# A change to a kernel

A Trainium2 kernel in raw Bass. Each change is traced through the code before it is run; then its result is given, and at the end why.

## The inputs

From the reference program:

~~~python
D_MODEL = 1024
BATCH = 1
SEQ = 1024
DEPTH = 1
DEC_BATCH = 8
DEC_SEQ = 8
PAST_LEN = 8192
PAGE_SIZE = 128
N_BRANCH = 4
W_BR = D_MODEL // 2
POOL_WINDOWS = (2, 4, 8, 16)
N_POOL_GROUPS = 4
POOL_GW = W_BR // N_POOL_GROUPS
POOL_PREV = max(POOL_WINDOWS) - 1
SCONV_K = 3
CCONV_K = 31
CHUNK = 128
N_SGU_GROUPS = 4
SGU_GW = W_BR // N_SGU_GROUPS
N_MEM = 256
N_XHEADS = 4
XHEAD_DIM = D_MODEL // N_XHEADS
D_FF = 4 * D_MODEL
EPS = 1e-6
SPLIT_POINTS = (W_BR, 2 * W_BR, 3 * W_BR, 4 * W_BR, 6 * W_BR, 8 * W_BR)
PROJ_W = 8 * W_BR + N_BRANCH * D_MODEL
kernel_name = 'gated_parallel_pool_conv_sgu_conformer_decoder_step'
~~~

The reference program's inputs, by name, type and shape:

~~~text
x_prompt: float32 [1, 1024, 1024]
x_sample: float32 [8, 8, 1024]
state_pool: float32 [1, 8, 15, 512]
state_sconv: float32 [1, 8, 2, 512]
state_cconv: float32 [1, 8, 30, 512]
cache_mem_k: float32 [1, 8, 256, 4, 256]
cache_mem_v: float32 [1, 8, 256, 4, 256]
mem_prompt: float32 [1, 256, 1024]
norm_mix_g: float32 [1, 1024]
w_in: float32 [1, 1024, 8192]
pool_w: float32 [1, 4, 128, 128]
pool_scale: float32 [1, 512]
sconv_w: float32 [1, 3, 512]
sgu_ln_g: float32 [1, 512]
sgu_ln_b: float32 [1, 512]
sgu_w: float32 [1, 4, 128, 128]
sgu_b: float32 [1, 4, 128]
cconv_w: float32 [1, 31, 512]
cconv_b: float32 [1, 512]
cconv_ln_g: float32 [1, 512]
cconv_ln_b: float32 [1, 512]
w_branch: float32 [1, 4, 512, 1024]
b_gate: float32 [1, 4, 1024]
w_mix_out: float32 [1, 1024, 1024]
norm_x_g: float32 [1, 1024]
norm_mem_g: float32 [1, 1024]
w_xq: float32 [1, 1024, 1024]
w_xk: float32 [1, 1024, 1024]
w_xv: float32 [1, 1024, 1024]
w_xo: float32 [1, 1024, 1024]
norm_ffn_g: float32 [1, 1024]
w_ff1: float32 [1, 1024, 4096]
w_ff2: float32 [1, 4096, 1024]
norm_f_g: float32 [1024]
~~~

## The kernel

This version passes the check below. Parts that the changes do not touch are left out, as marked.

~~~python
from contextlib import ExitStack
import concourse.bass as bass
from concourse import mybir
F32 = mybir.dt.float32
F32R = mybir.dt.float32r
ALU = mybir.AluOpType
ACT = mybir.ActivationFunctionType
AX_X = mybir.AxisListType.X
P = 128
D_MODEL = 1024
SEQ = 1024
DEC_B, DEC_L = 8, 8
N_SAMPLE = DEC_B * DEC_L
T = SEQ + N_SAMPLE
W_BR = 512
KT = D_MODEL // P
CT = W_BR // P
# ... lines 18 to 23 left out
POOL_H, SCONV_H, CCONV_H = 15, 2, 30
SCONV_K, CCONV_K = 3, 31
TOK_TILES = [(i * P, min(P, T - i * P)) for i in range(9)]
CW = 364
CHUNKS = [(0, CW), (CW, CW), (2 * CW, T - 2 * CW)]
TAIL = SEQ - 2 * CW
VA_CCW, VA_SCW, VA_PSC, VA_CCB, VA_LNG, VA_LNB, VA_SLG, VA_SLB, VA_N = 0, 31, 34, 35, 36, 37, 38, 39, 40
VB_MIX, VB_X, VB_FFN, VB_MEM, VB_GATE, VB_N = 0, 2, 4, 6, 8, 16
TILE = T * 4
REGION = KT * TILE
EXT_D = CCONV_H + SEQ + DEC_B * (CCONV_H + DEC_L)
EXT_A = POOL_H + SEQ + DEC_B * (POOL_H + DEC_L)
EXT_B = SCONV_H + SEQ + DEC_B * (SCONV_H + DEC_L)
IN_A, IN_BH, IN_BB, IN_BC, IN_CU, IN_CV, IN_DA, IN_DB, IN_G = 0, 4, 8, 12, 16, 20, 24, 28, 32
BRANCHES = [2, 0, 1, 3]
PHASE1 = ([("D", 0), ("D", 1)] + [("CV", g) for g in range(4)] +
          [("D", 2), ("K", 0), ("K", 1), ("D", 3), ("K", 2), ("D", 4), ("K", 3), ("D", 5), ("K", 4),
           ("D", 6), ("K", 5), ("D", 7), ("K", 6), ("K", 7)])
# ... lines 42 to 52 left out
N_OF = {step: N_P0 + 9 + n for n, step in enumerate(step for step in PHASE1 if step[0] != "K")}
N_CU = N_P0 + 9 + len(N_OF)
# ... lines 55 to 82 left out
assert sum(TAPS_D.values()) + sum(sum(t) for t in TAPS_CU) + sum(TAPS_A + TAPS_B) == CT * CCONV_K
# ... lines 84 to 94 left out
def _build(nc, a, o, scratch, ctx):
    base = nc.sbuf_base + (-nc.sbuf_base) % 32
    def at(name, shape, offset, dt=F32):
        return nc.alloc_sbuf_tensor_at(name, shape, dt, offset=base + offset)
    def S(name):
        return ctx.enter_context(nc.semaphore(name))
# ... lines 101 to 104 left out
    o_c = o_t + 3 * TILE
# ... lines 106 to 108 left out
    tmp = [at(f"tmp{i}", [P, T], o_t + i * TILE) for i in range(3)]
    ident = at("ident", [P, P], o_c)
    vec_b = at("vec_b", [P, VB_N * 4], o_c + 512)
    ones = at("ones", [P, 1], o_c + 768)
    assert o_c + 800 <= nc.sbuf_usable_end - base
    h_hi = at("h_hi", [P, KT, T], Q[0], F32R)
    h_lo = at("h_lo", [P, KT, T], Q[1], F32R)
    x_res = at("x_res", [P, KT, T], Q[0])
    xs_hi = at("xs_hi", [P, KT, T], Q[1], F32R)
    xs_lo = at("xs_lo", [P, KT, T], Q[2], F32R)
    merged = at("merged", [P, KT, T], Q[4])
    br_hi = [at(f"br_hi{i}", [P, CT, T], Q[3 - i], F32R) for i in range(2)]
    br_lo = [at(f"br_lo{i}", [P, CT, T], Q[3 - i] + CT * TILE, F32R) for i in range(2)]
    mv_hi = at("mv_hi", [P, KT, T], Q[3], F32R)
    mv_lo = at("mv_lo", [P, KT, T], Q[4], F32R)
    slots_d = at("slots_d", [P, 5, EXT_D], R1)
    xn = at("xn", [P, 2, 1024], R1)
    fbuf = at("fbuf", [P, 2, 1024], R1 + 8192)
    ws_raw = at("ws_raw", [P, HEADS, P], R1 + 16384)
    bd_raw = at("bd_raw", [N_SAMPLE, HEADS, N_SAMPLE], R1 + 18432)
    cc_raw = at("cc_raw", [120, 2, W_BR], R1 + 19456)
    pl_raw = at("pl_raw", [120, W_BR], R1 + 23552)
    oA = R1 + 27200
    xring = at("xring", [P, 4, 1024], oA)
    ext_a = at("ext_a", [P, 2, EXT_A], oA)
    sums = at("sums", [P, 2, EXT_A], oA + 9792)
    pooled = at("pooled", [P, T], oA + 19584)
    mem_hi = at("mem_hi", [P, KT, N_MEM], oA + 16384, F32R)
    mem_lo = at("mem_lo", [P, KT, N_MEM], oA + 24576, F32R)
    kv_out = at("kv_out", [P, MT, W_BR], oA + 12288)
    tail_d = at("tail_d", [N_SAMPLE, 2, W_BR], oA + 8192)
    tail_a = at("tail_a", [N_SAMPLE, 2, W_BR], oA + 23936)
    tail_b = at("tail_b", [N_SAMPLE, 2, W_BR], oA)
    v_out = at("v_out", [N_SAMPLE, W_BR], oA)
    oV = R1 + 59968
    v_tok = at("v_tok", [P, 9, W_BR], oV)
    b_h = at("b_h", [P, T], Q[4])
    ext_b = at("ext_b", [P, EXT_B], Q[4] + TILE)
# ... lines 147 to 152 stand in the diff
    st_pool = at("st_pool", [P, CT, 120], oK + 3072)
    st_sc = at("st_sc", [P, CT, 16], oK + 4992)
    vec_a = at("vec_a", [P, VA_N * 4], oK + 5248)
    pool_wt = at("pool_wt", [P, CT, P], oK + 5888)
    small = at("small", [P, 128], oK + 7936)
    assert oK + 8448 <= 5 * REGION
    sc_raw = at("sc_raw", [16, W_BR], o_t)
    vec_raw = at("vec_raw", [VA_N + VB_N, W_BR], o_t + 2048)
    ln_g = at("ln_g", [P, W_BR], o_t)
    ln_b = at("ln_b", [P, W_BR], o_t + 2048)
    bias_s = at("bias_s", [P, HEADS, P], o_t + TILE)
    tailbuf = at("tailbuf", [P, CT, CCONV_H + N_SAMPLE], o_t + TILE + 2048)
    ss = small[:, 0:11]
    bn = small[:, 16:70].rearrange("p (t s) -> p t s", t=9)
    bn_mv = small[:, 72:90].rearrange("p (t s) -> p t s", t=9)
    v_rstd = small[:, 91:100]
    inv_cnt = small[:, 104:119]
    kvring = at("kvring", [P, 4, MT * D_MODEL], Q[1])
    kt_hi = at("kt_hi", [P, KT, N_MEM], Q[1] + 32768, F32R)
    kt_lo = at("kt_lo", [P, KT, N_MEM], Q[1] + 40960, F32R)
    kt_s = at("kt_s", [P, 2, KT, N_MEM], Q[1] + 32768)
    v_hi = at("v_hi", [P, MT, D_MODEL], Q[1] + 49152, F32R)
    v_lo = at("v_lo", [P, MT, D_MODEL], Q[1] + 57344, F32R)
    ptm = at("ptm", [P, DEC_B, 2 * HEADS * N_SAMPLE], Q[1] + 49152)
    p_s = at("p_s", [N_SAMPLE, D_MODEL], Q[1] + 65536)
    pt_hi = [at(f"pt_hi{i}", [P, MT, 512], (o_t + TILE, Q[1])[i], F32R) for i in range(2)]
    pt_lo = [at(f"pt_lo{i}", [P, MT, 512], (o_t + 2 * TILE, Q[1] + 4096)[i], F32R) for i in range(2)]
    qm = [at(f"qm{i}", [P, KT * N_SAMPLE], o_t + TILE + (i // 2) * TILE + (i % 2) * 2048) for i in range(4)]
    probs = at("probs", [P, 4, N_MEM], o_t)
    sm = at("sm", [P, 60], o_t + 4096)
    y_tok = at("y_tok", [P, 9, D_MODEL], Q[1])
    gf = at("gf", [P, D_MODEL], Q[1] + 36864)
    junk = at("junk", [P, 2, D_MODEL], Q[1] + 40960)
    fst = at("fst", [P, 3, 9], Q[1] + 49152)
    PS = ctx.enter_context(nc.psum_tensor("PS", [P, 8, 512], F32))
    def pset(n):
        k = (n + (N_XO if n >= N_XO else 0)) % 2
        return PS[:, 3 * k:3 * k + 3, :]
    def accumulated(n, sems):
        return sems[n % 2], n // 2 + 1
    def y_bank(G):
        return PS[:, 6 + G, :] if G < 2 else pset(N_FF + 62)[:, 0, :]
    def flat(ap):
        return ap.rearrange("p a b -> p (a b)")
    def spans(ap):
        return [ap[:, 0:2 * CW].rearrange("p (c n) -> p c n", c=2), ap[:, 2 * CW:T]]
    def pspans(n):
        s = pset(n)
        return [s[:, 0:2, 0:CW], s[:, 2, 0:T - 2 * CW]]
    def pieces(ap):
        return [ap[:, 0:2 * CW].rearrange("p (c n) -> p c n", c=2), ap[:, 2 * CW:SEQ],
                ap[:, SEQ:T].rearrange("p (b l) -> p b l", b=DEC_B)]
    def ppieces(n):
        s = pset(n)
        return [s[:, 0:2, 0:CW], s[:, 2, 0:TAIL],
                s[:, 2, TAIL:TAIL + N_SAMPLE].rearrange("p (b l) -> p b l", b=DEC_B)]
    def epieces(ext, head):
        return [ext[:, head:head + 2 * CW].rearrange("p (c n) -> p c n", c=2), ext[:, head + 2 * CW:head + SEQ],
                eseq(ext, head, head)]
# ... lines 212 to 220 stand in the diff
    drained = [S("acc0_drained"), S("acc1_drained")]
# ... lines 222 to 227 stand in the diff
    def split_done(z, half=1):
        if Z_LANES <= z < S_GATE:
            return lane_split, z - Z_LANES + 1
        return w_split, 2 * pooled_slabs(z) + half + 1
    act_step, dve_step, pool_step = S("act_step"), S("dve_step"), S("pool_step")
    ident_ready, ones_ready, zeros_ready = S("ident_ready"), S("ones_ready"), S("zeros_ready")
    x_in = [S(f"x_in{i}") for i in range(4)]
    setup_in, maps_in, vec_in, bd_in, ws_masked = (S("setup_in"), S("maps_in"), S("vec_in"), S("bd_in"),
                                                    S("ws_masked"))
    sq_done, var_done, std_done, xn_ready = S("sq_done"), S("var_done"), S("std_done"), S("xn_ready")
    hhi_done, hlo_done = S("hhi_done"), S("hlo_done")
    late_in = S("late_in")
    outs = [S("ring_out0"), S("ring_out1")]
    ring_full = S("ring_full")
    state_out = S("state_out")
    v_var, v_std, v_norm = S("v_var"), S("v_std"), S("v_norm")
    v_rows_ready = S("v_rows_ready")
    sgu_out, conv_done = S("sgu_out"), S("conv_done")
    tails_ready, pool_in_ready = S("tails_ready"), S("pool_in_ready")
    kv_stored = S("kv_stored")
    dn_sum, dn_mean, dn_sq, dn_acc, dn_var, dn_std, dn_y, dn_out = (
        S("dn_sum"), S("dn_mean"), S("dn_sq"), S("dn_acc"), S("dn_var"), S("dn_std"), S("dn_y"), S("dn_out"))
    stage_in, br_hi_done, br_lo_done = S("stage_in"), S("br_hi_done"), S("br_lo_done")
    gated, mv_hi_done, mv_lo_done = S("gated"), S("mv_hi_done"), S("mv_lo_done")
    xres_in = [S(f"xres_in{i}") for i in range(4)]
    scaled, xs_hi_done, xs_lo_done, res_sq, sumsq = (
        S("scaled"), S("xs_hi_done"), S("xs_lo_done"), S("res_sq"), S("sumsq"))
    r_var, r_std, r_ready = S("r_var"), S("r_std"), S("r_ready")
    xs_used = S("xs_used")
    kv_in = [S(f"kv_in{i}") for i in range(4)]
    at_t, at_kh, at_kl, at_vh, at_vl = S("at_t"), S("at_kh"), S("at_kl"), S("at_vh"), S("at_vl")
    ks_a, ks_d, hid_hi = S("ks_a"), S("ks_d"), S("hid_hi")
    sc_ready, mx_ready, e_ready, rs_ready, p_ready, pt_ready, pt_hi_done, pt_lo_done, pv_ready, o_hi, o_lo = (
        S("sc_ready"), S("mx_ready"), S("e_ready"), S("rs_ready"), S("p_ready"), S("pt_ready"), S("pt_hi_done"),
        S("pt_lo_done"), S("pv_ready"), S("o_hi"), S("o_lo"))
# ... lines 263 to 309 left out
    def _(sp):
        def slab(z, src, i=None, per=0, kts=KT):
# ... lines 312 to 316 left out
            dst = w_raw[:, z % 2, :].rearrange("p (k n) -> p k n", k=kts)
            sp.dma_start(dst, src).then_inc(w_in_dram[z % 2], 16)
# ... lines 319 to 328 left out
        def load(dst, src, sem=setup_in):
            sp.dma_start(dst, src, allow_slow_non_contiguous=True).then_inc(sem, 16)
# ... lines 331 to 348 left out
        load(bias_s[:, :, :], a["sgu_b"][0].unsqueeze(0).broadcast_to([P, HEADS, P]), maps_in)
# ... lines 350 to 356 left out
        for ct in range(CT):
# ... lines 358 to 361 left out
        for ct in range(CT):
            slab(S_A + ct, w_in[:, :, (IN_A + ct) * P:(IN_A + ct + 1) * P])
        for ct in range(CT):
# ... lines 365 to 397 left out
        def kv_load(n):
            if n < 2:
                src = kv_dram[n]
            else:
                name = "cache_mem_k" if n < 10 else "cache_mem_v"
                src = a[name][0, (n - 2) % 8].rearrange("m h d -> m (h d)")
            sp.dma_start(kvring[:, n % 4, :].rearrange("p (m d) -> p m d", m=MT),
                         src.rearrange("(m p) d -> p m d", p=P)).then_inc(kv_in[n % 4], 16)
# ... lines 406 to 431 left out
        sp.dma_start(gf[:, :], a["norm_f_g"].unsqueeze(0).broadcast_to([P, D_MODEL])).then_inc(gf_in, 16)
        square(S_FF + 56, w_ff2[3], 2, 8)
        for t, (t0, tw) in enumerate(TOK_TILES):
            sp.wait_ge(y_ready, t + 1)
            dst = o["y_prompt"][0][t0:t0 + tw, :] if t < 8 else o["y_sample"].rearrange("b l d -> (b l) d")
            sp.dma_start(dst, y_tok[0:tw, t, :]).then_inc(y_out[t % 4], 16)
# ... lines 438 to 440 left out
    def _(pool):
# ... lines 442 to 444 left out
        nc.gpsimd.affine_select(out=ident[:, :], in_=ident[:, :], compare_op=ALU.not_equal, fill=1.0, base=0,
                                pattern=[[-1, P]], channel_multiplier=1).then_inc(ident_ready, 1)
        chain.link(nc.gpsimd.memset(bd_raw[:, :, :], 0.0))
        pool.wait_ge(pool_step, 2)
        for b in range(DEC_B):
            pool.dma_start(bd_raw[8 * b:8 * b + 8, :, 8 * b:8 * b + 8],
                           a["sgu_w"][0, :, 0:8, 0:8].rearrange("g t s -> t g s"),
                           allow_slow_non_contiguous=True).then_inc(bd_in, 16)
        def split(z, i=None):
            pool.wait_ge(w_in_dram[z % 2], 16 * (z // 2 + 1) if i is None else i * 16 + 16 * (z // 2 + 1))
            if i is not None:
                pool.wait_ge(w_begun, i * 2 + z)
            for half in range(2):
                cols = slice(512 * half, 512 * half + 512)
                nc.gpsimd.tensor_tensor(w_hi[:, z % 2, cols], w_raw[:, z % 2, cols],
                                        ones[:, 0:1].broadcast_to([P, 512]), ALU.mult).then_inc(w_hi_done, 1)
                count = 2 * pooled_slabs(z) + half + 1
                pool.wait_ge(w_hi_done, count if i is None else i * 4 + count)
                nc.gpsimd.tensor_tensor(w_lo[:, z % 2, cols], w_raw[:, z % 2, cols],
                                        w_hi[:, z % 2, cols].bitcast(F32), ALU.subtract).then_inc(w_split, 1)
        split(0)
        pool.wait_ge(bd_in, 16 * DEC_B)
        pool.wait_ge(setup_in, SETUP)
        nc.gpsimd.affine_select(out=ws_raw[:, :, :], in_=ws_raw[:, :, :], compare_op=ALU.is_ge, fill=0.0, base=0,
                                pattern=[[0, HEADS], [-1, P]], channel_multiplier=1).then_inc(ws_masked, 1)
        nc.gpsimd.affine_select(out=bd_raw[:, :, :], in_=bd_raw[:, :, :], compare_op=ALU.is_ge, fill=0.0, base=0,
                                pattern=[[0, HEADS], [-1, N_SAMPLE]], channel_multiplier=1).then_inc(ws_masked, 1)
        for t in range(11):
            pool.wait_ge(hhi_done, t + 1)
            pool.wait_ge(*scaled_tile(t))
            hi, lo = hsplit(t)
            fb = fbuf[:, t % 2, 0:KT * x_height(t)].rearrange("p (k n) -> p k n", k=KT)
            nc.gpsimd.tensor_tensor(lo, fb, hi.bitcast(F32), ALU.subtract).then_inc(hlo_done, 1)
            if t == 8:
                split(1)
# ... lines 480 to 485 stand in the diff
        pool.wait_ge(kv_in[1], 16)
        pool.wait_ge(ready[(N_Q + 7) % 2], (N_Q + 7) // 2 + 1)
        nc.gpsimd.tensor_tensor(flat(v_hi[:, :, :]), kvring[:, 1, :], ones[:, 0:1].broadcast_to([P, MT * D_MODEL]),
                                ALU.mult).then_inc(at_vh, 1)
        pool.wait_ge(at_vh, 1)
        nc.gpsimd.tensor_tensor(flat(v_lo[:, :, :]), kvring[:, 1, :], flat(v_hi[:, :, :]).bitcast(F32),
                                ALU.subtract).then_inc(at_vl, 1)
        pool.wait_ge(pv_ready, 14)
        for r in range(4):
            ins = nc.gpsimd.memset(qm[r][:, :], 0.0)
        ins.then_inc(qm_zero, 1)
        pool.wait_ge(pv_ready, 16)
        nc.gpsimd.memset(ptm[:, :, :], 0.0).then_inc(ptm_zero, 1)
        with pool.Fori(0, (S_END - S_XO) // 2) as i:
            for j in range(2):
                split(S_XO + j, i)
    @block.tensor
    def _(pe):
        tr = nc.tensor.transpose
        mmul = nc.tensor.matmul
        def take(n, i=None, per=0):
            if i is None:
                if n >= 2:
                    pe.wait_ge(drained[n % 2], n // 2)
            else:
                pe.wait_ge(drained[n % 2], i * (per // 2) + n // 2)
        def take_aux(name):
            if AUX[name] > 0:
                pe.wait_ge(aux_drained, AUX[name])
        def terms(slot, ofs, r_hi, r_lo):
            wh, wl = w_hi[:, slot, ofs:ofs + P], w_lo[:, slot, ofs:ofs + P]
            return ((wh, r_hi), (wh, r_lo), (wl, r_hi))
        def wait_half(z, half, i=None, per_z=0):
            sem, count = split_done(z, half)
            pe.wait_ge(sem, count if i is None else i * (2 * per_z) + count)
        def product(n, z, r_hi, r_lo, i=None, per_n=0, per_z=0, kts=KT, ofs=None, wait_slab=True, arrive=None,
                    between=None, signal=True, used=None):
            take(n, i, per_n)
            acc = pset(n)
            first = wait_slab
            for kt in range(kts):
# ... lines 527 to 531 left out
                for e, (w, r) in enumerate(terms(z % 2, o0, r_hi, r_lo)):
                    for c, (c0, cw) in enumerate(CHUNKS):
                        mm = mmul(acc[:, c, 0:cw], w, r[:, kt, c0:c0 + cw],
                                  start=(kt == 0 and e == 0), stop=(kt == kts - 1 and e == 2))
                        if first:
                            mm.then_inc(w_begun, 1)
                            first = False
# ... lines 539 to 545 left out
        def ones_sum(n, tile, wait):
            take(n)
            pe.wait_ge(*wait)
            for c, (c0, cw) in enumerate(CHUNKS):
                mm = mmul(pset(n)[:, c, 0:cw], ones[:, 0:1].broadcast_to([P, P]), tile[:, c0:c0 + cw],
# ... lines 551 to 567 left out
        def square_sum(name, n, count):
            take_aux(name)
            pe.wait_ge(sumsq, count)
            for c in range(3):
                dst = PS[:, 6 + c, :] if c < 2 else pset(n)[:, 2, CW:CW + N_SAMPLE]
                mm = mmul(dst, ones[:, 0:1].broadcast_to([P, P]), tmp[0][:, 512 * c:min(512 * c + 512, T)],
# ... lines 574 to 603 left out
        def v_prompt(g):
            take_aux(f"v{g}a")
            n = N_OF["CV", g]
# ... lines 607 to 610 left out
        def v_sample(g):
            take_aux(f"v{g}b")
            tr(PS[0:N_SAMPLE, 6, 0:P], vring[:, g % 2, SEQ:T], ident[:, :]).then_inc(aux_ready, 1)
        def tails(name, head, count):
            take_aux(name)
            pe.wait_ge(tails_ready, count)
            for ct in range(CT):
                tr(PS[0:N_SAMPLE, 6, ct * P:(ct + 1) * P], tailbuf[:, ct, CCONV_H:], ident[:, :])
                mm = tr(PS[0:head, 7, ct * P:(ct + 1) * P], tailbuf[:, ct, 0:head], ident[:, :])
# ... lines 620 to 651 left out
        n_first = N_OF["D", 0]
# ... lines 653 to 689 left out
        between = {("D", 1): {0: [lambda: normalised(9)], 2: [lambda: normalised(10)], 4: [conv_states],
# ... lines 691 to 693 left out
                   ("D", 2): v_rows(3, 8)}
        pe.wait_ge(aux_drained, AUX["m0"])
        for z, (kind, j) in enumerate(PHASE1):
            if kind == "K":
                kv_group(f"K{j // 4}", z, j % 4)
            elif z > 0:
                product(N_OF[kind, j], z, h_hi, h_lo, between=between.get((kind, j)))
        for g in range(HEADS):
            product(N_CU + 2 * g, S_CU + 3 * g, h_hi, h_lo)
            if g == 0:
                tails("tail_d", CCONV_H, CT)
# ... lines 705 to 708 left out
            acc = flat(pset(n))
            for t in range(8):
                mmul(acc[:, t * P:(t + 1) * P], v_tok[:, t, g * P:(g + 1) * P], ws_t[:, g, :], start=True, stop=True)
            mmul(acc[:, SEQ:T], v_tok[0:N_SAMPLE, 8, g * P:(g + 1) * P], bd_t[:, g, :],
# ... lines 713 to 726 left out
        for ct in range(CT):
# ... lines 728 to 827 left out
        for b in range(DEC_B):
# ... lines 829 to 843 left out
        sample_scores(DEC_B - 1)
# ... lines 845 to 850 left out
        for b in range(DEC_B):
# ... lines 852 to 893 left out
        def y_sample_rows(m):
            take_aux(f"y{m}b")
            tr(PS[0:N_SAMPLE, 6, 0:P], x_res[:, m, SEQ:T], ident[:, :]).then_inc(aux_ready, 1)
# ... lines 897 to 919 left out
    def _(act):
# ... lines 921 to 930 left out
        def load(dst, src, sem):
            act.dma_start(dst, src, allow_slow_non_contiguous=True).then_inc(sem, 16)
# ... lines 933 to 938 left out
        def ring_free(k):
            if k >= 2:
                act.wait_ge(outs[k % 2], 16 * (k // 2))
        vectors = [(vec_raw[row:row + a[name].shape[1], :], a[name][0])
                   for name, row in (("cconv_w", VA_CCW), ("sconv_w", VA_SCW))]
        vectors += [(vec_raw[row:row + 1, :], a[name]) for name, row in (
            ("pool_scale", VA_PSC), ("cconv_b", VA_CCB), ("cconv_ln_g", VA_LNG), ("cconv_ln_b", VA_LNB),
# ... lines 946 to 950 left out
        for dst, src in vectors[:4]:
            load(dst, src, vec_in)
# ... lines 953 to 968 left out
        for s_ in range(9 + 3):
# ... lines 970 to 973 left out
            if s_ < 2:
                for dst, src in (vectors[4:8], vectors[8:])[s_]:
                    load(dst, src, vec_in)
            if 3 <= s_ < 12:
                token_hi(s_ - 3)
            if s_ == 2:
# ... lines 980 to 982 left out
                copy(vec_a[:, :].rearrange("p (r c) -> p r c", c=CT), tables[:, 0:VA_N, :])
# ... lines 984 to 988 left out
            if s_ == 8:
# ... lines 990 to 992 left out
                for dst, name in ((ln_g, "sgu_ln_g"), (ln_b, "sgu_ln_b")):
                    load(dst[:, :], a[name].broadcast_to([P, W_BR]), late_in)
        load(o["new_pool_sample"][0][:, 0:POOL_H - DEC_L, :], a["state_pool"][0][:, DEC_L:, :], state_out)
        load(o["new_cconv_sample"][0][:, 0:CCONV_H - DEC_L, :], a["state_cconv"][0][:, DEC_L:, :], state_out)
        def memory_hi_and_states():
# ... lines 998 to 1001 left out
            for half in range(2):
                for ct in range(CT):
                    ins = copy(eheads(slots_d[:, ct + 1, :], CCONV_H)[:, 4 * half:4 * half + 4, :],
                               PS[:, 6 + half, ct * 120:(ct + 1) * 120].rearrange("p (b l) -> p b l", b=4))
            ins.then_inc(aux_drained, 1)
        def x_out(t):
# ... lines 1008 to 1012 left out
            act.dma_start(xt_dram[:, :, t0:t0 + tw].rearrange("k p t -> p k t"),
                          oring[:, t % 2, 0:KT * tw].rearrange("p (k t) -> p k t", k=KT)).then_inc(outs[t % 2], 16)
# ... lines 1015 to 1020 left out
        def store_ring(k, dst, ready_sem, count):
            act.wait_ge(ready_sem, count)
            act.dma_start(dst, oring[:, k % 2, :]).then_inc(outs[k % 2], 16)
        def store_rows(aux_name, stage, head, new, out_prompt, out_sample):
            act.wait_ge(aux_ready, AUX[aux_name] + 1)
            copy(stage[:, 0, :], PS[0:N_SAMPLE, 6, :])
            copy(stage[0:head, 1, :], PS[0:head, 7, :]).then_inc(aux_drained, 1)
            act.wait_ge(aux_drained, AUX[aux_name] + 1)
            act.dma_start(out_prompt[0, 0], stage[0:head, 1, :]).then_inc(state_out, 16)
            for b in range(DEC_B):
                act.dma_start(out_sample[0, b][out_sample.shape[2] - new:, :],
                              stage[DEC_L * (b + 1) - new:DEC_L * (b + 1), 0, :]).then_inc(state_out, 16)
        def kv_rows(which, g):
# ... lines 1034 to 1041 left out
            for dst in (out, kv_dram[which]):
                act.dma_start(dst[:, g * W_BR:(g + 1) * W_BR].rearrange("(m p) c -> p m c", p=P),
                              kv_out[:, :, :]).then_inc(kv_stored, 16)
        for z, (kind, j) in enumerate(PHASE1):
            if z not in (7, 12, 16):
                slab_hi(z + 1)
            if kind == "D" and j == 4:
                act.wait_ge(v_var, 1)
                nc.scalar.activation(v_rstd, v_rstd, ACT.Sqrt).then_inc(v_std, 1)
            if kind == "D" and j % 2 == 0:
                if j > 0:
                    n = N_OF["D", j - 1]
# ... lines 1054 to 1059 left out
                drain(N_OF["D", j], tmp[2][:, :], ACT.Sigmoid)
# ... lines 1061 to 1064 left out
            if kind == "CV":
# ... lines 1066 to 1072 left out
                drain(N_OF["CV", j], vring[:, j % 2, :], ACT.Gelu_apprx_tanh)
            if kind == "K" and j % 4 == 3:
                kv_rows(0, j // 4)
        for g in range(HEADS):
# ... lines 1077 to 1081 left out
            if g == 0:
                store_rows("tail_d", tail_d, CCONV_H, DEC_L, o["new_cconv_prompt"], o["new_cconv_sample"])
# ... lines 1084 to 1096 left out
        def extend(g):
# ... lines 1098 to 1100 left out
            if g == 2:
                act.wait_ge(tails_ready, CT + 1)
            wait_ready(n)
            e = ext_a[:, g % 2, :]
            copy(eheads(e, POOL_H), st_pool[:, g, :].rearrange("p (b l) -> p b l", b=DEC_B))
# ... lines 1106 to 1111 left out
        for g in range(CT):
# ... lines 1113 to 1118 left out
            drain(n, oring[:, (RING_A + g) % 2, :], scale=va(VA_PSC, g))
            store_ring(RING_A + g, br_dram[0, g], drained[n % 2], n // 2 + 1)
            slab_hi(S_A + 3 + g)
        def stage_load(u, i=None):
            q, ct = u // 4, u % 4
            k = BRANCHES[q]
            if i is None:
                if u >= 1:
                    act.wait_ge(br_lo_done, u)
                act.wait_ge(outs[(RING_OF[k] + ct) % 2], 16 * ((RING_OF[k] + ct) // 2 + 1))
                act.dma_start(stage_of(q), br_dram[k, ct]).then_inc(stage_in, 16)
            else:
                act.wait_ge(br_lo_done, i * 2 + u)
                src = br_dram[k][bass.ds(i * 2 + ct, 1)].rearrange("o p t -> p (o t)")
                act.dma_start(stage_of(q), src).then_inc(stage_in, 16)
# ... lines 1134 to 1141 left out
        for ct in range(CT):
            if ct == 0:
                store_rows("tail_a", tail_a, POOL_H, DEC_L, o["new_pool_prompt"], o["new_pool_sample"])
# ... lines 1145 to 1155 left out
            if ct == 1:
                act.wait_ge(dn_mean, 1)
                for c in range(CT):
                    if c >= 2:
                        act.wait_ge(dn_acc, c - 1)
                    nc.scalar.activation(tmp[2 if c == 0 else 0][:, :], slots_d[:, c, 0:T],
# ... lines 1162 to 1166 left out
        for ct in range(CT):
# ... lines 1168 to 1170 left out
            nc.scalar.activation(oring[:, k % 2, :], slots_d[:, ct, 0:T], ACT.Silu, bias=va(VA_LNB, ct),
                                 scale=va(VA_LNG, ct)).then_inc(dn_out, 1)
# ... lines 1173 to 1175 left out
        for j in range(2):
            act.wait_ge(outs[j], 16 * len(range(j, 25, 2)))
# ... lines 1178 to 1217 left out
        def query_hi(m, n, i=None):
            act.wait_ge(drained[n % 2], n // 2 + 1 if i is None else i + (n // 2 + 1))
            dst = mv_hi[:, m, :] if i is None else flat(mv_hi[:, bass.ds(i * 2 + m, 1), :])
            copy(dst, tmp[1 + m % 2][:, :]).then_inc(mv_hi_done, 1)
# ... lines 1222 to 1258 left out
        for b in range(DEC_B):
# ... lines 1260 to 1268 left out
        act.wait_ge(so_ready, DEC_B)
        copy(p_s[:, :].rearrange("p (h d) -> p h d", h=HEADS), PS[0:N_SAMPLE, 4:8, 0:HEAD_DIM]).then_inc(so_copied, 1)
        act.wait_ge(so_t, 1)
        copy(mv_hi[:, :, SEQ:T], PS[:, 3, :].rearrange("p (k t) -> p k t", k=KT)).then_inc(so_hi, 1)
        residual_tiles(1, N_XO)
        root(1)
        def hidden(m, n, count, i=None):
            act.wait_ge(drained[n % 2], n // 2 + 1 if i is None else i + (n // 2 + 1))
            act.wait_ge(hid_ready, count if i is None else i * 2 + count)
            nc.scalar.activation(tmp[2][:, :], tmp[1][:, :], ACT.Square).then_inc(relu_done, 1)
            act.wait_ge(relu_done, count + 1 if i is None else i * 2 + (count + 1))
            dst = mv_hi[:, m, :] if i is None else flat(mv_hi[:, bass.ds(i * 2 + m, 1), :])
            copy(dst, tmp[2][:, :]).then_inc(hid_hi, 1)
# ... lines 1282 to 1325 left out
    def _(dve):
# ... lines 1327 to 1338 left out
        def token_scaled(t):
# ... lines 1340 to 1342 left out
            if t >= 2:
                dve.wait_ge(hhi_done, t - 1)
                dve.wait_ge(hlo_done, t - 1)
            h = x_height(t)
            row = VB_MIX if t < 9 else VB_MEM
            gain = vec_b[:, 4 * row:4 * row + KT].unsqueeze(2).broadcast_to([P, KT, h])
            v.tensor_tensor(fbuf[:, t % 2, 0:KT * h].rearrange("p (k n) -> p k n", k=KT),
                            tile_psum(t)[:, 0:KT * h].rearrange("p (k n) -> p k n", k=KT),
                            gain, ALU.mult).then_inc(scaled_tile(t)[0], 1)
        def token_normalised(t):
            h = x_height(t)
            dve.wait_ge(std_done, t + 1)
            link(v.reciprocal(ss[0:h, t:t + 1], ss[0:h, t:t + 1]))
            if t >= 2:
                dve.wait_ge(*tile_transposed(t - 2))
            v.tensor_scalar(xn[0:h, t % 2, :], xring[0:h, t % 4, :], ss[0:h, t:t + 1], None,
                            ALU.mult).then_inc(xn_ready, 1)
        for s_ in range(11 + 2):
            if s_ < 11:
                h = x_height(s_)
                dve.wait_ge(sq_done, s_ + 1)
                v.tensor_scalar(ss[0:h, s_:s_ + 1], ss[0:h, s_:s_ + 1], 1.0 / D_MODEL, EPS, ALU.mult,
                                ALU.add).then_inc(var_done, 1)
            if 1 <= s_ <= 11:
                token_normalised(s_ - 1)
            if s_ >= 2:
                token_scaled(s_ - 2)
        dve.wait_ge(hlo_done, 11)
        dve.wait_ge(hhi_done, 11)
        dve.wait_ge(aux_ready, AUX["cc"] + 1)
        for ct in range(CT):
            ins = v.memset(slots_d[:, ct + 1, 0:CCONV_H], 0.0)
        link(ins)
        def conv_taps(count):
            for _ in range(count):
                ct, j = taps[0] // CCONV_K, taps[0] % CCONV_K
# ... lines 1379 to 1396 stand in the diff
            dve.wait_ge(lane_hi, z - Z_LANES + 1)
            v.tensor_tensor(w_lo[:, z % 2, :], w_raw[:, z % 2, :], w_hi[:, z % 2, :].bitcast(F32),
                            ALU.subtract).then_inc(lane_split, 1)
            conv_taps(TAPS_D.get(z, 0))
        def keep_tails(ext, head, ct):
            v.tensor_copy(tailbuf[:, ct, 0:head], ext[:, SEQ:SEQ + head])
            v.tensor_copy(tailbuf[:, ct, CCONV_H:].rearrange("p (b l) -> p b l", b=DEC_B),
                          eseq(ext, head, head)).then_inc(tails_ready, 1)
        def v_normalised(t0):
            for t in range(t0, t0 + 3):
                tw = TOK_TILES[t][1]
                vt = v_tok[0:tw, t, :]
                v.tensor_scalar(vt, vt, bn_mv[0:tw, t, 0:1], v_rstd[0:tw, t:t + 1], ALU.subtract,
                                ALU.mult).then_inc(v_norm, 1)
        def sample_v_rows():
            dve.wait_ge(v_norm, 9)
            dve.wait_ge(aux_ready, AUX["x8"] + 1)
            link(v.tensor_tensor(v_out[:, :], v_tok[0:N_SAMPLE, 8, :], ln_g[0:N_SAMPLE, :], ALU.mult))
            v.tensor_tensor(v_out[:, :], v_out[:, :], ln_b[0:N_SAMPLE, :], ALU.add).then_inc(v_rows_ready, 1)
        for ct in range(CT):
            n, n_b = N_OF["D", 2 * ct + 1], N_OF["D", 2 * ct]
            wait_ready(n)
            dve.wait_ge(drained[n_b % 2], n_b // 2 + 1)
            ext = slots_d[:, ct + 1, :]
            for s, g, d in zip(ppieces(n), pieces(tmp[2]), epieces(ext, CCONV_H)):
                ins = v.tensor_tensor(d, s, g, ALU.mult)
            ins.then_inc(drained[n % 2], 1)
            dve.wait_ge(drained[n % 2], n // 2 + 1)
            keep_tails(ext, CCONV_H, ct)
            if ct == 1:
                slab_lo(11)
                dve.wait_ge(aux_drained, AUX["v3b"] + 1)
                for t, (t0, tw) in enumerate(TOK_TILES):
                    ins = v.bn_stats(bn[0:tw, t, :], v_tok[0:tw, t, :])
                link(ins)
                for t, (t0, tw) in enumerate(TOK_TILES):
                    ins = v.bn_aggr(bn_mv[0:tw, t, :], bn[0:tw, t, :])
                link(ins)
                v.tensor_scalar(v_rstd.unsqueeze(2), bn_mv[:, :, 1:2], EPS, None, ALU.add).then_inc(v_var, 1)
                dve.wait_ge(v_std, 1)
                link(v.reciprocal(v_rstd, v_rstd))
                dve.wait_ge(late_in, 32)
                slab_lo(12)
            if ct == 0:
                slab_lo(3)
                dve.wait_ge(maps_in, 32)
                dve.wait_ge(aux_ready, AUX["rs"] + 1)
                v.tensor_tensor(flat(bias_s[:, :, :]), PS[:, 6, :], flat(bias_s[:, :, :]),
                                ALU.add).then_inc(aux_drained, 1)
                for z in range(4, 11):
                    slab_lo(z)
# ... lines 1448 to 1464 stand in the diff
            k = RING_C + g
            z = S_CU + 3 * g
            slab_lo(z + 2)
            conv_taps(TAPS_CU[g][0])
            slab_lo(z + 3)
            wait_ready(n)
            dve.wait_ge(drained[(n - 1) % 2], (n - 1) // 2 + 1)
            dve.wait_ge(outs[k % 2], 16 * (k // 2))
            acc, dst = flat(pset(n)), oring[:, k % 2, :]
            v.scalar_tensor_tensor(out=dst[:, 0:SEQ].rearrange("p (n t) -> p n t", n=8),
                                   in0=acc[:, 0:SEQ].rearrange("p (n t) -> p n t", n=8), scalar=va(VA_SLG, g),
                                   in1=bias_s[:, g, :].unsqueeze(1).broadcast_to([P, 8, P]),
                                   op0=ALU.mult, op1=ALU.add)
            v.scalar_tensor_tensor(out=dst[:, SEQ:T].rearrange("p (n t) -> p n t", n=DEC_B),
                                   in0=acc[:, SEQ:T].rearrange("p (n t) -> p n t", n=DEC_B), scalar=va(VA_SLG, g),
                                   in1=bias_s[:, g, 0:DEC_L].unsqueeze(1).broadcast_to([P, DEC_B, DEC_L]),
                                   op0=ALU.mult, op1=ALU.add).then_inc(drained[n % 2], 1)
            dve.wait_ge(drained[n % 2], n // 2 + 1)
            v.tensor_tensor(dst, dst, vring[:, g % 2, :], ALU.mult).then_inc(sgu_out, 1)
            slab_lo(z + 4)
            conv_taps(TAPS_CU[g][1])
        dve.wait_ge(aux_drained, AUX["V1"] + 1)
        dve.wait_ge(aux_drained, AUX["tail_d"] + 1)
        dve.wait_ge(kv_stored, 8 * 16)
        dve.wait_ge(state_out, 16 * (2 + 9 + 1))
        for j in range(2):
            ins = v.memset(ext_a[:, j, 0:POOL_H], 0.0)
        link(ins)
        for g in range(CT):
            n = N_A_IN[g]
            dve.wait_ge(drained[n % 2], n // 2 + 1)
            e = ext_a[:, g % 2, :]
            keep_tails(e, POOL_H, g)
            src = e
            for lv in range(g + 1):
                s = 1 << lv
                dst = sums[:, lv % 2, :]
                lo = 2 * s - 1
                link(v.tensor_tensor(dst[:, lo:EXT_A], src[:, lo:EXT_A], src[:, lo - s:EXT_A - s], ALU.add))
                src = dst
# ... lines 1505 to 1507 left out
            pairs = ((pooled[:, 0:SEQ], src[:, POOL_H:POOL_H + SEQ], e[:, POOL_H:POOL_H + SEQ]),
                     (pooled[:, SEQ:T].rearrange("p (b l) -> p b l", b=DEC_B), eseq(src, POOL_H, POOL_H),
                      eseq(e, POOL_H, POOL_H)))
            for dst, sm_, x_ in pairs:
                ins = v.scalar_tensor_tensor(out=dst, in0=sm_, scalar=1.0 / w, in1=x_, op0=ALU.mult,
                                             op1=ALU.subtract)
            link(ins)
            link(v.tensor_tensor(pooled[:, 0:w - 1], src[:, POOL_H:POOL_H + w - 1], inv_cnt[:, 0:w - 1], ALU.mult))
# ... lines 1516 to 1533 left out
        for ct in range(CT):
# ... lines 1535 to 1539 left out
            v.tensor_copy(eheads(ext_b, SCONV_H), st_sc[:, ct, :].rearrange("p (b l) -> p b l", b=DEC_B))
            for s, g, d in zip(ppieces(n_c), pieces(b_h), epieces(ext_b, SCONV_H)):
                ins = v.tensor_tensor(d, s, g, ALU.mult)
# ... lines 1543 to 1546 left out
            acc = vring[:, 0, :]
            for j in range(SCONV_K):
                w = va(VA_SCW + j, ct)
                for dst, src in ((acc[:, 0:SEQ], ext_b[:, j:j + SEQ]),
                                 (acc[:, SEQ:T].rearrange("p (b l) -> p b l", b=DEC_B), eseq(ext_b, SCONV_H, j))):
                    if j == 0:
                        ins = v.tensor_scalar(dst, src, w, None, ALU.mult)
                    else:
                        ins = v.scalar_tensor_tensor(out=dst, in0=src, scalar=w, in1=dst, op0=ALU.mult, op1=ALU.add)
                link(ins)
            if ct == 0:
                conv_taps(TAPS_B[1])
                for c in range(1, CT):
                    ins = v.tensor_tensor(tmp[2][:, :], slots_d[:, 0, 0:T] if c == 1 else tmp[2][:, :],
                                          slots_d[:, c, 0:T], ALU.add)
# ... lines 1562 to 1564 left out
            if ct == 1:
                n = N_MEAN
                wait_ready(n)
                for c in range(CT):
                    for s, d in zip(pspans(n), spans(slots_d[:, c, 0:T])):
                        ins = v.scalar_tensor_tensor(out=d, in0=s, scalar=-1.0 / W_BR, in1=d, op0=ALU.mult,
                                                     op1=ALU.add)
# ... lines 1572 to 1574 left out
            if ct == 2:
                n = N_VAR
                wait_ready(n)
                for s, d in zip(pspans(n), spans(tmp[2])):
                    ins = v.tensor_scalar(d, s, 1.0 / W_BR, EPS, ALU.mult, ALU.add)
# ... lines 1580 to 1583 left out
            dve.wait_ge(outs[k % 2], 16 * (k // 2))
            wait_ready(nb_)
            for s, x_, d in zip(pspans(nb_), spans(acc), spans(oring[:, k % 2, :])):
                ins = v.tensor_tensor(d, s, x_, ALU.mult)
# ... lines 1588 to 1593 left out
            if ct == 2:
                dve.wait_ge(dn_std, 1)
                link(v.reciprocal(tmp[2][:, :], tmp[2][:, :]))
                for c in range(CT):
                    v.tensor_tensor(slots_d[:, c, 0:T], slots_d[:, c, 0:T], tmp[2][:, :], ALU.mult).then_inc(dn_y, 1)
            if ct == 1:
                for c in range(1, CT):
                    dve.wait_ge(dn_sq, c + 1)
                    v.tensor_tensor(tmp[2][:, :], tmp[2][:, :], tmp[0][:, :], ALU.add).then_inc(dn_acc, 1)
# ... lines 1603 to 1605 left out
        assert taps[0] == CT * CCONV_K
        for j in range(2):
            dve.wait_ge(outs[j], 16 * len(range(j, 25, 2)))
        dve.sem_inc(gated, 1)
        for q in range(4):
            with dve.Fori(0, 2) as i:
                for mm_ in range(4):
# ... lines 1613 to 1618 left out
                    for s, d in zip(pspans(n), spans(g_t)):
                        ins = v.tensor_tensor(d, s, d, ALU.mult)
# ... lines 1621 to 1625 left out
                    else:
                        v.tensor_tensor(m_t, m_t, g_t[:, :], ALU.add).then_inc(gated, 1)
# ... lines 1628 to 1634 left out
        def residual_tiles(ph, n0, row):
# ... lines 1636 to 1638 left out
            with dve.Fori(0, 4) as i:
                for j in range(2):
# ... lines 1641 to 1644 left out
                    for s, d in zip(pspans(n), spans(x_f)):
                        ins = v.tensor_tensor(d, s, d, ALU.add)
                    ins.then_inc(drained[n % 2], 1)
                    dve.wait_ge(drained[n % 2], i + (n // 2 + 1))
                    v.tensor_scalar(tmp[1][:, :], x_f, vec_b[:, bass.ds(i * 2 + (4 * row + j), 1)], None,
                                    ALU.mult).then_inc(scaled, 1)
                    dve.wait_ge(res_sq, i * 2 + (8 * ph + j + 1))
                    v.tensor_tensor(tmp[0][:, :], tmp[0][:, :], tmp[2][:, :], ALU.add).then_inc(sumsq, 1)
# ... lines 1653 to 1658 left out
        def inverse_rms(ph, n):
            dve.wait_ge(aux_ready, AUX[f"sum{ph}"] + 1)
            v.tensor_scalar(tmp[0][:, 0:SEQ], flat(PS[:, 6:8, :]), 1.0 / D_MODEL, EPS, ALU.mult,
                            ALU.add).then_inc(aux_drained, 1)
            wait_ready(n)
            dve.wait_ge(aux_drained, AUX[f"sum{ph}"] + 1)
            v.tensor_scalar(tmp[0][:, SEQ:T], pset(n)[:, 2, CW:CW + N_SAMPLE], 1.0 / D_MODEL, EPS, ALU.mult,
                            ALU.add).then_inc(r_var, 1)
# ... lines 1667 to 1673 left out
        def query(m, n, count, i=None):
# ... lines 1675 to 1677 left out
            for s, r, d in zip(pspans(n), spans(tmp[0]), spans(t_)):
                ins = v.tensor_tensor(d, s, r, ALU.mult)
            ins.then_inc(drained[n % 2], 1)
            dve.wait_ge(drained[n % 2], cnt)
            dve.wait_ge(mv_hi_done, count + 1 if i is None else i * 2 + (count + 1))
# ... lines 1683 to 1695 left out
        def row_max(u):
            k = u % 4
            dve.wait_ge(sc_ready, u + 1)
            link(v.tensor_reduce(sm[:, k:k + 1], PS[:, k, 0:N_MEM], AX_X, ALU.max))
            v.tensor_scalar(sm[:, 4 + k:5 + k], sm[:, k:k + 1], -scale, None, ALU.mult).then_inc(mx_ready, 1)
        def masked_query(b):
            q3 = qm[b % 4][:, :].rearrange("p (k t) -> p k t", k=KT)
            if b >= 4:
                dve.wait_ge(ss_ready, b - 3)
                link(v.memset(q3[:, :, DEC_L * (b - 4):DEC_L * (b - 3)], 0.0))
            s0 = SEQ + DEC_L * b
            v.tensor_tensor(q3[:, :, DEC_L * b:DEC_L * (b + 1)], mv_hi[:, :, s0:s0 + DEC_L].bitcast(F32),
                            mv_lo[:, :, s0:s0 + DEC_L].bitcast(F32), ALU.add).then_inc(qm_ready, 1)
# ... lines 1709 to 1733 left out
        for b in range(DEC_B):
# ... lines 1735 to 1740 left out
        dve.wait_ge(ss_ready, DEC_B)
        n64 = N_SAMPLE
        link(v.tensor_reduce(sm[0:n64, 16:20], PS[0:n64, 4:8, 0:N_MEM], AX_X, ALU.max))
        v.tensor_scalar(sm[0:n64, 20:24], sm[0:n64, 16:20], -scale, None, ALU.mult).then_inc(sm_mx, 1)
        dve.wait_ge(sm_e, HEADS)
        link(v.reciprocal(sm[0:n64, 28:32], sm[0:n64, 24:28]))
        for h in range(HEADS):
            ps_h = p_s[:, h * N_MEM:(h + 1) * N_MEM]
            ins = v.tensor_scalar(ps_h, ps_h, sm[0:n64, 28 + h:29 + h], None, ALU.mult)
# ... lines 1750 to 1753 left out
        for b in range(DEC_B):
            ins = v.tensor_copy(ptm[:, b, :].rearrange("p (j t) -> p j t", t=n64)[:, :, DEC_L * b:DEC_L * (b + 1)],
                                blocks[:, :, DEC_L * b:DEC_L * (b + 1)])
        ins.then_inc(sm_pt, 1)
        dve.wait_ge(so_hi, 1)
        v.tensor_tensor(mv_lo[:, :, SEQ:T], PS[:, 3, :].rearrange("p (k t) -> p k t", k=KT),
                        mv_hi[:, :, SEQ:T].bitcast(F32), ALU.subtract).then_inc(so_lo, 1)
        residual_tiles(1, N_XO, VB_FFN)
        inverse_rms(1, N_FF)
        def hidden(m, n, count, i=None):
            cnt = n // 2 + 1 if i is None else i + (n // 2 + 1)
            dve.wait_ge(ready[n % 2], cnt)
            for s, r, d in zip(pspans(n), spans(tmp[0]), spans(tmp[1])):
                ins = v.scalar_tensor_tensor(out=d, in0=s, scalar=0.0, in1=r, op0=ALU.max, op1=ALU.mult)
            ins.then_inc(drained[n % 2], 1)
            dve.wait_ge(hid_hi, count + 1 if i is None else i * 2 + (count + 1))
# ... lines 1770 to 1772 left out
        for c in range(4):
# ... lines 1774 to 1785 left out
            with dve.Fori(0, 4 if c < 3 else 3) as i:
                for j in range(2):
# ... lines 1788 to 1790 left out
                    for s, d in zip(pspans(n), spans(x_f)):
                        ins = v.tensor_tensor(d, s, d, ALU.add)
# ... lines 1793 to 1795 left out
        for s, d in zip(pspans(n), spans(x_res[:, KT - 2, :])):
            ins = v.tensor_tensor(d, s, d, ALU.add)
        ins.then_inc(drained[n % 2], 1)
        def add_last(c):
# ... lines 1800 to 1802 left out
            v.tensor_tensor(x_, pset(N_FF + 63)[:, c, 0:cw], x_, ALU.add).then_inc(last_added, 1)
        def y_root(G):
# ... lines 1805 to 1807 left out
            link(v.tensor_tensor(f[0], f[0], f[1], ALU.add))
            link(v.tensor_tensor(f[0], f[0], f[2], ALU.add))
            v.tensor_scalar(f[0], f[0], 1.0 / D_MODEL, EPS, ALU.mult, ALU.add).then_inc(fs_var, 1)
            dve.wait_ge(fs_std, G + 1)
            link(v.reciprocal(f[0], f[0]))
        def y_scaled(G):
            for t in Y_GROUPS[G]:
                tw = TOK_TILES[t][1]
                y_ = y_tok[0:tw, t, :]
                v.scalar_tensor_tensor(out=y_, in0=y_, scalar=fst[0:tw, 0, t:t + 1], in1=gf[0:tw, :],
                                       op0=ALU.mult, op1=ALU.mult).then_inc(y_ready, 1)
# ... lines 1819 to 1831 left out
_OUTS = {
    "y_prompt": (1, SEQ, D_MODEL),
    "y_sample": (DEC_B, DEC_L, D_MODEL),
    "new_pool_prompt": (1, 1, POOL_H, W_BR),
    "new_sconv_prompt": (1, 1, SCONV_H, W_BR),
    "new_cconv_prompt": (1, 1, CCONV_H, W_BR),
    "mem_k_prompt": (1, 1, N_MEM, HEADS, HEAD_DIM),
    "mem_v_prompt": (1, 1, N_MEM, HEADS, HEAD_DIM),
    "new_pool_sample": (1, DEC_B, POOL_H, W_BR),
    "new_sconv_sample": (1, DEC_B, SCONV_H, W_BR),
    "new_cconv_sample": (1, DEC_B, CCONV_H, W_BR),
    "sgu_v_sample": (1, DEC_B, DEC_L, W_BR),
# ... lines 1844 to 1864 left out
~~~

## The check

Each version is built for the chip and then run in the instruction-level simulator with its race detector on. The run must end, and the outputs must be finite and agree with the reference within bounds. A version can fail by a data race, a semaphore race, a deadlock, NaN or inf, wrong values, a read of memory that it has not written, or a refusal by the build. The simulator fills memory that was never written with NaN and refuses most reads of bytes that still belong to an earlier tile.

## Change 1, to the kernel above

~~~diff
--- before.py
+++ after.py
@@ -147,6 +147,7 @@
     oR = R1 + 78464
     vring = at("vring", [P, 2, T], oR)
     oring = at("oring", [P, 2, T], oR + 2 * TILE)
+    prod = at("prod", [P, DEC_B, DEC_L, CCONV_K], oR + 2 * TILE)
     oK = oR + 4 * TILE
     ws_t = at("ws_t", [P, HEADS, P], oK)
     bd_t = at("bd_t", [N_SAMPLE, HEADS, N_SAMPLE], oK + 2048)
@@ -212,9 +213,14 @@
     def eseq(ext, head, first):
         s = ext[:, head + SEQ:head + SEQ + DEC_B * (head + DEC_L)].rearrange("p (b l) -> p b l", b=DEC_B)
         return s[:, :, first:first + DEC_L]
+    def eseqs(ext, head, first, count):
+        s = ext[:, head + SEQ:head + SEQ + DEC_B * (head + DEC_L)].rearrange("p (b l) -> p b l", b=DEC_B)
+        return s[:, :, first:first + count]
     def eheads(ext, head):
         s = ext[:, head + SEQ:head + SEQ + DEC_B * (head + DEC_L)].rearrange("p (b l) -> p b l", b=DEC_B)
         return s[:, :, 0:head]
+    def sample_sums(ct):
+        return slots_d[:, ct + 1, CCONV_H + SEQ:CCONV_H + SEQ + N_SAMPLE]
     def va(row, ct):
         return vec_a[:, 4 * row + ct:4 * row + ct + 1]
     ready = [S("acc0_ready"), S("acc1_ready")]
@@ -222,6 +228,7 @@
     aux_ready, aux_drained = S("aux_ready"), S("aux_drained")
     w_in_dram = [S("w_raw0"), S("w_raw1")]
     w_hi_done, w_split, w_begun = S("w_hi_done"), S("w_split"), S("w_begun")
+    sample_prod, sample_sum = S("sample_prod"), S("sample_sum")
     lane_hi, lane_split = S("lane_hi"), S("lane_split")
     def pooled_slabs(z):
         return z if z < Z_LANES else z - (S_GATE - Z_LANES)
@@ -480,6 +487,20 @@
         for z in range(2, Z_LANES):
             pool.wait_ge(w_begun, z)
             split(z)
+        for ct in range(CT):
+            n = N_OF["D", 2 * ct + 1]
+            pool.wait_ge(drained[n % 2], n // 2 + 1)
+            if ct >= 1:
+                pool.wait_ge(sample_sum, ct)
+            else:
+                pool.wait_ge(outs[0], 16 * 5)
+                pool.wait_ge(outs[1], 16 * 4)
+            taps_w = vec_a[:, 4 * VA_CCW:4 * (VA_CCW + CCONV_K)].rearrange("p (j c) -> p c j", c=4)[:, ct, :]
+            for l in range(DEC_L):
+                ins = nc.gpsimd.tensor_tensor(prod[:, :, l, :],
+                                              eseqs(slots_d[:, ct + 1, :], CCONV_H, l, CCONV_K),
+                                              taps_w.unsqueeze(1).broadcast_to([P, DEC_B, CCONV_K]), ALU.mult)
+            ins.then_inc(sample_prod, 1)
         with pool.Fori(0, (S_XO - S_GATE) // 2) as i:
             for j in range(2):
                 split(S_GATE + j, i)
@@ -1379,18 +1400,26 @@
                 taps[0] += 1
                 acc, ext = slots_d[:, ct, 0:T], slots_d[:, ct + 1, :]
                 w = va(VA_CCW + j, ct)
-                pairs = ((acc[:, 0:SEQ], ext[:, j:j + SEQ]),
-                         (acc[:, SEQ:T].rearrange("p (b l) -> p b l", b=DEC_B), eseq(ext, CCONV_H, j)))
-                for dst, src in pairs:
-                    if j == 0:
-                        ins = v.tensor_scalar(dst, src, w, va(VA_CCB, ct), ALU.mult, ALU.add)
-                    else:
-                        ins = v.scalar_tensor_tensor(out=dst, in0=src, scalar=w, in1=dst, op0=ALU.mult, op1=ALU.add)
+                dst, src = acc[:, 0:SEQ], ext[:, j:j + SEQ]
+                if j == CCONV_K - 1 and ct > 0:
+                    sample_biased(ct)
+                if j == 0:
+                    ins = v.tensor_scalar(dst, src, w, va(VA_CCB, ct), ALU.mult, ALU.add)
+                else:
+                    ins = v.scalar_tensor_tensor(out=dst, in0=src, scalar=w, in1=dst, op0=ALU.mult, op1=ALU.add)
                 if j == CCONV_K - 1:
                     ins.then_inc(conv_done, 1)
                     dve.wait_ge(conv_done, ct + 1)
                 else:
                     link(ins)
+        def sample_biased(ct):
+            v.tensor_scalar(slots_d[:, ct, SEQ:T], sample_sums(ct), va(VA_CCB, ct), None, ALU.add)
+        def sample_reduced(ct):
+            dve.wait_ge(sample_prod, ct + 1)
+            dve.wait_ge(tails_ready, ct + 1)
+            v.tensor_reduce(sample_sums(ct).rearrange("p (b l) -> p b l", b=DEC_B), prod[:, :, :, :], AX_X,
+                            ALU.add).then_inc(sample_sum, 1)
+            dve.wait_ge(sample_sum, ct + 1)
         def slab_lo(z):
             if not Z_LANES <= z < S_GATE:
                 return
@@ -1448,17 +1477,22 @@
             if ct == 1:
                 v_normalised(0)
                 slab_lo(13)
+                sample_reduced(0)
+                sample_biased(0)
                 slab_lo(14)
             if ct == 2:
                 slab_lo(15)
                 v_normalised(3)
+                sample_reduced(1)
                 for z in range(16, 19):
                     slab_lo(z)
             if ct == 3:
                 slab_lo(19)
+                sample_reduced(2)
                 slab_lo(20)
                 v_normalised(6)
                 sample_v_rows()
+                sample_reduced(3)
                 slab_lo(21)
         for g in range(HEADS):
             n = N_CU + 2 * g + 1
~~~

### Trace

1. The hunks in order.
 - `prod` is a new SBUF name over `oring` at `oR + 2 * TILE`.
 - `eseqs` and `sample_sums(ct)` are new views. The second is 64 columns of slot ct+1, starting at 1054.
 - Two new semaphores are `sample_prod` and `sample_sum`.
 - Pool gains a loop over four ct between the early slabs and the `S_GATE` loop: 8 multiplies each, reading `slots_d` and `vec_a` and writing `prod`.
 - `conv_taps` on Vector keeps only the prompt columns. `sample_biased` and `sample_reduced` supply the sample columns.
 - Four `sample_reduced` calls and one `sample_biased(0)` enter the D loop.

2. Space and shapes. `prod` takes 8·8·31·4 = 7936 bytes per partition, and `oring` has 2·4352 = 8704, so it fits below `oK`. In `eseqs`, l runs 0 to 7, and 7 + 31 = 38 is exactly the sequence width 30 + 8. The slot width is 30 + 1024 + 8·38 = 1358, so the last read stays inside it. `taps_w` picks column 4·j + ct, which matches `va(VA_CCW + j, ct)`. Each multiply is [P, 8, 31] in fp32 with SBUF operands only, which is legal for Pool. The reduce goes from [P, 8, 8, 31] to [P, 8, 8] along the free axis, also in fp32.

3. Arithmetic. prod[b, l, j] = ext[b, l + j]·w[j]. The removed code accumulated `eseq(ext, CCONV_H, j)`, that is ext[b, j + l], times the same weight, plus `VA_CCB`. The sum over j plus `sample_biased` gives the same value; only the rounding order differs.

4. Does `prod` overwrite a live `oring`? Pool waits `outs[0]` ≥ 80 and `outs[1]` ≥ 64 at ct = 0. `x_out(t)` stores tiles 0 to 8: five on `outs[0]`, four on `outs[1]`. The constant 25 in `range(j, 25, 2)` is those 9 plus 16 branch tiles, so both counts are full counts. The Trainium skill says a DMA's data has landed only at the full increment, and that is what is waited for. The next `oring` writer is Vector in the CU loop, after `sample_reduced(3)` has waited `sample_sum` 4 in its own program. Nothing of `prod` is live then.

5. Can `prod` be refilled too early? For ct = 1, Pool waits `sample_sum` 1, incremented by the reduce that read trip 0. Trips 2 and 3 wait for 2 and 3. In the other direction the reduce waits `sample_prod` ct + 1, set by the last of eight multiplies. The Trainium skill describes each Q7 core as starting its share of the next instruction after finishing its own, with completion requiring all eight. The eighth increment therefore covers the seven before it. The multiplies write disjoint l rows of `prod` and read only `slots_d` and `vec_a`, so the skill's warning about a core reading what another core wrote does not apply between them.

6. The `drained` waits. Among non-K steps, D1, D3, D5 and D7 have indexes 1, 7, 9 and 11, all of one parity. `take(n)` holds step n until n − 2 has drained, so count n // 2 + 1 has one source. That increment is on Vector's product write into `ext`, so the sample columns Pool reads are written.

7. Are the 30 head columns written before Pool's first read? Activation writes them in `memory_hi_and_states`, and PE runs `conv_states` at kt 4 of D1. For ct ≥ 1, D3 follows the CV steps, whose `take_aux` waits on the aux drains, so `drained` for D3 carries the order. For ct = 0 the order may come through a later aux take inside D1, or through the place where Activation calls the function. Those lines are left out (691 to 693, 1061 to 1064). This access stays the least certain.

8. `vec_a`: Activation copies it at `s_ == 2`, before `token_hi(0)` at `s_ == 3`. Pool has already waited `hhi_done` up to 11, from later instructions of that FIFO engine. Ordered.

9. Do the sums clobber live columns? `sample_sums(ct)` covers 1054 to 1117 of slot ct+1. Prompt taps of conv ct read up to 30 + 1024 = 1054, exclusive, so they do not touch. `keep_tails` reads the sample columns, and `sample_reduced` waits `tails_ready` ct + 1. Pool's reads are done at `sample_prod`. The write is clean.

10. `sample_biased(ct)` writes columns 1024 to 1087 of slot ct. These overlap the prompt tail that conv ct−1 reads, and sums(ct−1). For ct ≥ 1 it runs at j = 30 of conv ct, after `dve.wait_ge(conv_done, ct)` from the previous conv. `sample_biased(ct−1)` has by then read its sums. For ct = 0 it writes slot 0, which is nobody's `ext`. Its input is visible because of `dve.wait_ge(sample_sum, ct + 1)`. The later `conv_done` increment, or a later `link`, on the same in-order queue follows its output.

11. Does tap 30 of conv ct run after `sample_reduced(ct)`? Conv 1 cannot begin until D3 is written at ct = 1, and its sums come after `slab_lo(15)`. Conv 2's sums come after `slab_lo(19)`, and conv 3's before `slab_lo(21)`. `TAPS_D` is left out, so the counts cannot be formed. Many taps are reserved for CU, A and B, and the separate `sample_biased(0)` fits a conv 0 that ends before its sums exist. No printed line puts tap 61 or 92 too early.

12. Cycles. Vector at `sample_reduced(0)` needs Pool trip 0, which needs D1 drained at Vector's ct = 0 and the `x_out` stores. Trip 3 needs D7 drained at the head of Vector's ct = 3, and `sample_sum` 3 from `sample_reduced(2)`, which precedes `sample_reduced(3)`. The phase 1 lane slabs are split by Activation and Vector, so Pool blocking here starves only the gate slabs, which come later. No cycle appears.

13. Weighing. Ring reuse, slot reuse and both handshakes close on printed waits. The riskiest new access is Pool's first read of the slot 1 heads, ordered only through lines left out; from ct = 1 the `drained` wait closes it. Next is the tap schedule against `sample_reduced`. Neither shows a fault in the printed code, so a pass is forecast, with a data race at ct = 0 as the main alternative.

Verdict before the run: it passes the check (chance of passing: 69 in 100).

### Result

The version passed the check.

## Why change 1 passed

A near version read memory that it had not written, or went out of bounds:

~~~text
RuntimeError: Attempt to read data for sbuf tensor oring_92 (id: 49) accessed memory that's potentially conflicting with
  - prod_93 (line 98, 
~~~

From that version to this one:

~~~diff
--- before.py
+++ after.py
@@ -493,4 +493,7 @@
             if ct >= 1:
                 pool.wait_ge(sample_sum, ct)
+            else:
+                pool.wait_ge(outs[0], 16 * 5)
+                pool.wait_ge(outs[1], 16 * 4)
             taps_w = vec_a[:, 4 * VA_CCW:4 * (VA_CCW + CCONV_K)].rearrange("p (j c) -> p c j", c=4)[:, ct, :]
             for l in range(DEC_L):
@@ -1399,6 +1402,7 @@
                 w = va(VA_CCW + j, ct)
                 dst, src = acc[:, 0:SEQ], ext[:, j:j + SEQ]
+                if j == CCONV_K - 1 and ct > 0:
+                    sample_biased(ct)
                 if j == 0:
-                    v.tensor_scalar(acc[:, SEQ:T], sample_sums(ct), va(VA_CCB, ct), None, ALU.add)
                     ins = v.tensor_scalar(dst, src, w, va(VA_CCB, ct), ALU.mult, ALU.add)
                 else:
@@ -1409,4 +1413,6 @@
                 else:
                     link(ins)
+        def sample_biased(ct):
+            v.tensor_scalar(slots_d[:, ct, SEQ:T], sample_sums(ct), va(VA_CCB, ct), None, ALU.add)
         def sample_reduced(ct):
             dve.wait_ge(sample_prod, ct + 1)
@@ -1462,5 +1468,4 @@
                 slab_lo(12)
             if ct == 0:
-                sample_reduced(0)
                 slab_lo(3)
                 dve.wait_ge(maps_in, 32)
@@ -1472,19 +1477,21 @@
             if ct == 1:
                 v_normalised(0)
-                sample_reduced(1)
                 slab_lo(13)
+                sample_reduced(0)
+                sample_biased(0)
                 slab_lo(14)
             if ct == 2:
                 slab_lo(15)
                 v_normalised(3)
-                sample_reduced(2)
+                sample_reduced(1)
                 for z in range(16, 19):
                     slab_lo(z)
             if ct == 3:
                 slab_lo(19)
+                sample_reduced(2)
                 slab_lo(20)
-                sample_reduced(3)
                 v_normalised(6)
                 sample_v_rows()
+                sample_reduced(3)
                 slab_lo(21)
         for g in range(HEADS):
~~~

The likeliest break is the reuse of `oring`. `prod` is laid at `oR + 2 * TILE`, the address of `oring`, and takes 7936 of its 8704 bytes per partition. `x_out` sends `oring[:, t % 2, ...]` to `xt_dram` by DMA. With five stores on `outs[0]` and four on `outs[1]`, Pool's first multiply must come after all nine.

`pool.wait_ge(outs[0], 16 * 5)` and `pool.wait_ge(outs[1], 16 * 4)` enforce that. The Trainium skill supplies the rule: only a DMA's full semaphore increment means its data has landed, so 80 and 64 are the completion counts.

The near version lacked both waits. Its Pool waited for `drained` of D1, which says nothing about those stores. The message names a read of `oring_92` against `prod_93`. The reader is likely an `x_out` store, since the message does not name the instruction.

At the other end, Vector's CU loop writes `oring` again only after `sample_reduced(3)` has waited for `sample_sum` 4. Between trips, `pool.wait_ge(sample_sum, ct)` protects `prod`. The other hunks also move the reductions and the bias; no run separates them from the waits. The chip itself was not run.

The trace in hindsight. Step 4 decided it: it named the two waits and their counts of 80 and 64. The near run, which lacked both waits, failed on that ring, though no run tests the counts themselves. Step 12 is false in "starves only the gate slabs": Pool's `v_hi` and `v_lo` work, the `qm` and `ptm` memsets and the `S_XO` splits stand later on the same queue and wait as well. Step 4 partly rested on left-out lines for the call sites of `x_out`, step 7 for the slot 1 heads at ct = 0, and step 11 for `TAPS_D`. The pass settles these in the simulator: no race was reported on the heads, no wait hung, and the outputs agreed.

To carry over. When a new buffer is laid over a ring that DMAs still read, check that its first writer is ordered, by its own wait or through another engine's, after the full completion of every earlier store that reads its bytes; a wait on the data it consumes need not cover those stores.
